# PEER feed-forward: dense expert block count raised from 28 to 32, with a fourth share buffer, a second dot-output scratch area and reworked block, bank and weighing schedules

A Trainium2 kernel in raw Bass, reviewed for correctness before it was run.

## The reference

~~~python
import jax, jax.numpy as jnp
from jax import lax
import numpy as np
D_MODEL = 2048
BATCH = 1
SEQ = 256
DEPTH = 1
RMS_EPS = 1e-6
ATTN_HEADS = 16
ATTN_HEAD_DIM = 128
Q_LORA = 512
KV_LORA = 256
IDX_HEADS = 16
IDX_DIM = 64
INDEX_TOPK = 256
Q_BLOCK = 128
SSM_EXPAND = 2
SSM_INNER = SSM_EXPAND * D_MODEL
SSM_HEAD_DIM = 64
SSM_HEADS = SSM_INNER // SSM_HEAD_DIM
SSM_GROUPS = 8
SSM_HEADS_PER_GROUP = SSM_HEADS // SSM_GROUPS
SSM_STATE = 128
SSM_CONV = 4
SSM_CONV_DIM = SSM_INNER + 2 * SSM_GROUPS * SSM_STATE
SSM_CHUNK = 256
PEER_HEADS = 8
PEER_NKEYS = 128
PEER_EXPERTS = PEER_NKEYS * PEER_NKEYS
PEER_KEY_DIM = 128
PEER_TOPK = 16
PEER_BLOCK = 128
IN_WIDTHS = (Q_LORA, KV_LORA, IDX_DIM, IDX_HEADS, SSM_INNER, SSM_CONV_DIM, SSM_HEADS, D_MODEL, D_MODEL)
IN_WIDTH = sum(IN_WIDTHS)
IN_OFFSETS = tuple(int(o) for o in np.cumsum(IN_WIDTHS)[:-1])
kernel_name = "hybrid_dsa_mamba2_peer_block"
def rms_norm(x, g):
    xf = x.astype(jnp.float32)
    y = xf * lax.rsqrt(jnp.mean(xf * xf, axis=-1, keepdims=True) + RMS_EPS)
    return (y * g.astype(jnp.float32)).astype(x.dtype)
def to_blocks(a, blk):
    b, s = a.shape[:2]
    return a.reshape(b, s // blk, blk, *a.shape[2:]).swapaxes(0, 1)
def from_blocks(a):
    nb, b, blk = a.shape[:3]
    return a.swapaxes(0, 1).reshape(b, nb * blk, *a.shape[3:])
def sparse_attention(q, k, v, q_idx, k_idx, w_idx):
    b, s = q.shape[:2]
    k_top = min(INDEX_TOPK, s // 4)
    n_blk = s // Q_BLOCK
    s_pos = jnp.arange(s)
    scale = ATTN_HEAD_DIM ** -0.5
    idx_scale = IDX_DIM ** -0.5
    def block(args):
        t0, qb, qib, wib = args
        t_pos = t0 + jnp.arange(Q_BLOCK)
        logits = jnp.einsum('bqhd,bsd->bqhs', qib, k_idx)
        score = jnp.einsum('bqhs,bqh->bqs', jax.nn.relu(logits), wib).astype(jnp.float32) * idx_scale
        causal = s_pos[None, :] <= t_pos[:, None]
        score = jnp.where(causal[None], score, -jnp.inf)
        _, sel = lax.top_k(score, k_top)
        kg = jax.vmap(lambda kk, ii: kk[ii])(k, sel)
        vg = jax.vmap(lambda vv, ii: vv[ii])(v, sel)
        att = jnp.einsum('bqhd,bqkhd->bqhk', qb, kg).astype(jnp.float32) * scale
        valid = sel <= t_pos[None, :, None]
        att = jnp.where(valid[:, :, None, :], att, -jnp.inf)
        p = jax.nn.softmax(att, axis=-1).astype(vg.dtype)
        return jnp.einsum('bqhk,bqkhd->bqhd', p, vg)
    t0s = jnp.arange(n_blk) * Q_BLOCK
    out = lax.map(block, (t0s, to_blocks(q, Q_BLOCK), to_blocks(q_idx, Q_BLOCK), to_blocks(w_idx, Q_BLOCK)))
    return from_blocks(out)
def ssd_scan(xs, dt, a_neg, bm, cm):
    b, s = xs.shape[:2]
    pad = (-s) % SSM_CHUNK
    n_c = (s + pad) // SSM_CHUNK
    def chunks(a):
        a = jnp.pad(a, [(0, 0), (0, pad)] + [(0, 0)] * (a.ndim - 2))
        return a.reshape(b, n_c, SSM_CHUNK, *a.shape[2:]).swapaxes(0, 1)
    causal = jnp.tril(jnp.ones((SSM_CHUNK, SSM_CHUNK), bool))
    def step(state, inp):
        xc, dtc, bc, cc = inp
        cum = jnp.cumsum(dtc * a_neg, axis=1)
        diff = cum[:, :, None, :] - cum[:, None, :, :]
        decay = jnp.exp(jnp.where(causal[None, :, :, None], diff, -jnp.inf))
        cb = jnp.repeat(jnp.einsum('btgn,bsgn->btsg', cc, bc), SSM_HEADS_PER_GROUP, axis=-1)
        y_intra = jnp.einsum('btsh,bshp->bthp', cb * decay * dtc[:, None, :, :], xc)
        ch = jnp.repeat(cc, SSM_HEADS_PER_GROUP, axis=2)
        bh = jnp.repeat(bc, SSM_HEADS_PER_GROUP, axis=2)
        y_inter = jnp.einsum('bthn,bhpn->bthp', ch, state) * jnp.exp(cum)[..., None]
        w_end = jnp.exp(cum[:, -1:, :] - cum) * dtc
        new_state = state * jnp.exp(cum[:, -1, :])[:, :, None, None] + jnp.einsum('bsh,bshn,bshp->bhpn', w_end, bh, xc)
        return new_state, y_intra + y_inter
    state0 = jnp.zeros((b, SSM_HEADS, SSM_HEAD_DIM, SSM_STATE), jnp.float32)
    _, y = lax.scan(step, state0, (chunks(xs), chunks(dt), chunks(bm), chunks(cm)))
    return y.swapaxes(0, 1).reshape(b, n_c * SSM_CHUNK, SSM_HEADS, SSM_HEAD_DIM)[:, :s]
def mamba2_mixer(z, xbc, dt_raw, conv_w, conv_b, dt_bias, a_log, d_skip, g_ssm):
    b, s = z.shape[:2]
    xbc = lax.conv_general_dilated(xbc, conv_w[:, None, :], window_strides=(1,), padding=[(SSM_CONV - 1, 0)],
                                   dimension_numbers=('NWC', 'WIO', 'NWC'), feature_group_count=SSM_CONV_DIM) + conv_b
    xbc = jax.nn.silu(xbc)
    xs, bm, cm = jnp.split(xbc, [SSM_INNER, SSM_INNER + SSM_GROUPS * SSM_STATE], axis=-1)
    xs = xs.reshape(b, s, SSM_HEADS, SSM_HEAD_DIM).astype(jnp.float32)
    bm = bm.reshape(b, s, SSM_GROUPS, SSM_STATE).astype(jnp.float32)
    cm = cm.reshape(b, s, SSM_GROUPS, SSM_STATE).astype(jnp.float32)
    dt = jax.nn.softplus(dt_raw.astype(jnp.float32) + dt_bias.astype(jnp.float32))
    a_neg = -jnp.exp(a_log.astype(jnp.float32))
    y = ssd_scan(xs, dt, a_neg, bm, cm)
    y = y + d_skip.astype(jnp.float32)[:, None] * xs
    y = y.reshape(b, s, SSM_INNER) * jax.nn.silu(z.astype(jnp.float32))
    yg = y.reshape(b, s, SSM_GROUPS, SSM_INNER // SSM_GROUPS)
    yg = yg * lax.rsqrt(jnp.mean(yg * yg, axis=-1, keepdims=True) + RMS_EPS)
    y = yg.reshape(b, s, SSM_INNER) * g_ssm.astype(jnp.float32)
    return y.astype(z.dtype)
def peer_ffn(h, w_peer_q, peer_keys, peer_u, peer_v):
    b, s, _ = h.shape
    q = (h @ w_peer_q).reshape(b, s, PEER_HEADS, 2, PEER_KEY_DIM)
    sc = jnp.einsum('bshcd,hckd->bshck', q, peer_keys).astype(jnp.float32)
    s1, i1 = lax.top_k(sc[..., 0, :], PEER_TOPK)
    s2, i2 = lax.top_k(sc[..., 1, :], PEER_TOPK)
    cand_s = (s1[..., :, None] + s2[..., None, :]).reshape(b, s, PEER_HEADS, PEER_TOPK * PEER_TOPK)
    cand_i = (i1[..., :, None] * PEER_NKEYS + i2[..., None, :]).reshape(b, s, PEER_HEADS, PEER_TOPK * PEER_TOPK)
    top_s, pos = lax.top_k(cand_s, PEER_TOPK)
    eid = jnp.take_along_axis(cand_i, pos, axis=-1)
    gate = jax.nn.softmax(top_s, axis=-1).astype(h.dtype)
    def block(args):
        hb, eb, gb = args
        u = peer_u[eb]
        act = jax.nn.gelu(jnp.einsum('bthkd,btd->bthk', u, hb), approximate=False)
        vv = peer_v[eb]
        return jnp.einsum('bthk,bthkd->btd', gb * act, vv)
    out = lax.map(block, (to_blocks(h, PEER_BLOCK), to_blocks(eid, PEER_BLOCK), to_blocks(gate, PEER_BLOCK)))
    return from_blocks(out)
def hybrid_layer(x, g_norm1, w_in, g_cq, g_ckv, w_uq, w_ukv, g_qn, g_kn, w_iq, w_o_attn,
                 conv_w, conv_b, dt_bias, a_log, d_skip, g_ssm, w_o_ssm, w_out,
                 g_norm2, w_peer_q, peer_keys, peer_u, peer_v):
    b, s, _ = x.shape
    h = rms_norm(x, g_norm1)
    proj = h @ w_in
    c_q, c_kv, k_idx, w_idx, z, xbc, dt_raw, gate_a, gate_b = jnp.split(proj, IN_OFFSETS, axis=-1)
    cq = rms_norm(c_q, g_cq)
    ckv = rms_norm(c_kv, g_ckv)
    q = rms_norm((cq @ w_uq).reshape(b, s, ATTN_HEADS, ATTN_HEAD_DIM), g_qn)
    kv = (ckv @ w_ukv).reshape(b, s, ATTN_HEADS, 2 * ATTN_HEAD_DIM)
    k = rms_norm(kv[..., :ATTN_HEAD_DIM], g_kn)
    v = kv[..., ATTN_HEAD_DIM:]
    q_idx = (cq @ w_iq).reshape(b, s, IDX_HEADS, IDX_DIM)
    attn = sparse_attention(q, k, v, q_idx, k_idx, w_idx * IDX_HEADS ** -0.5)
    y_a = attn.reshape(b, s, ATTN_HEADS * ATTN_HEAD_DIM) @ w_o_attn
    y_b = mamba2_mixer(z, xbc, dt_raw, conv_w, conv_b, dt_bias, a_log, d_skip, g_ssm) @ w_o_ssm
    mixed = jax.nn.sigmoid(gate_a) * y_a + jax.nn.sigmoid(gate_b) * y_b
    x = x + mixed @ w_out
    x = x + peer_ffn(rms_norm(x, g_norm2), w_peer_q, peer_keys, peer_u, peer_v)
    return x
def setup_inputs(seed: int = 0) -> dict:
    key = jax.random.key(seed)
    ks = jax.random.split(key, 26)
    L = DEPTH
    f32 = jnp.float32
    def nrm(k, shape, fan_in):
        return jax.random.normal(k, shape, f32) * (fan_in ** -0.5)
    def gain(k, n):
        return 1.0 + 0.02 * jax.random.normal(k, (L, n), f32)
    dt0 = jnp.exp(jax.random.uniform(ks[13], (L, SSM_HEADS), f32, minval=float(np.log(1e-3)), maxval=float(np.log(1e-1))))
    return {
        "x": jax.random.normal(ks[0], (BATCH, SEQ, D_MODEL), f32),
        "g_norm1": gain(ks[1], D_MODEL),
        "w_in": nrm(ks[2], (L, D_MODEL, IN_WIDTH), D_MODEL),
        "g_cq": gain(ks[3], Q_LORA),
        "g_ckv": gain(ks[4], KV_LORA),
        "w_uq": nrm(ks[5], (L, Q_LORA, ATTN_HEADS * ATTN_HEAD_DIM), Q_LORA),
        "w_ukv": nrm(ks[6], (L, KV_LORA, ATTN_HEADS * 2 * ATTN_HEAD_DIM), KV_LORA),
        "g_qn": gain(ks[7], ATTN_HEAD_DIM),
        "g_kn": gain(ks[8], ATTN_HEAD_DIM),
        "w_iq": nrm(ks[9], (L, Q_LORA, IDX_HEADS * IDX_DIM), Q_LORA),
        "w_o_attn": nrm(ks[10], (L, ATTN_HEADS * ATTN_HEAD_DIM, D_MODEL), ATTN_HEADS * ATTN_HEAD_DIM),
        "conv_w": nrm(ks[11], (L, SSM_CONV, SSM_CONV_DIM), SSM_CONV),
        "conv_b": 0.02 * jax.random.normal(ks[12], (L, SSM_CONV_DIM), f32),
        "dt_bias": dt0 + jnp.log(-jnp.expm1(-dt0)),
        "a_log": jnp.log(jax.random.uniform(ks[14], (L, SSM_HEADS), f32, minval=1.0, maxval=16.0)),
        "d_skip": 1.0 + 0.1 * jax.random.normal(ks[15], (L, SSM_HEADS), f32),
        "g_ssm": gain(ks[16], SSM_INNER),
        "w_o_ssm": nrm(ks[17], (L, SSM_INNER, D_MODEL), SSM_INNER),
        "w_out": nrm(ks[18], (L, D_MODEL, D_MODEL), D_MODEL),
        "g_norm2": gain(ks[19], D_MODEL),
        "w_peer_q": nrm(ks[20], (L, D_MODEL, PEER_HEADS * 2 * PEER_KEY_DIM), D_MODEL),
        "peer_keys": nrm(ks[21], (L, PEER_HEADS, 2, PEER_NKEYS, PEER_KEY_DIM), PEER_KEY_DIM),
        "peer_u": nrm(ks[22], (L, PEER_EXPERTS, D_MODEL), D_MODEL),
        "peer_v": nrm(ks[23], (L, PEER_EXPERTS, D_MODEL), PEER_HEADS),
    }
def reference(x, g_norm1, w_in, g_cq, g_ckv, w_uq, w_ukv, g_qn, g_kn, w_iq, w_o_attn,
              conv_w, conv_b, dt_bias, a_log, d_skip, g_ssm, w_o_ssm, w_out,
              g_norm2, w_peer_q, peer_keys, peer_u, peer_v):
    for layer in range(DEPTH):
        x = hybrid_layer(x, g_norm1[layer], w_in[layer], g_cq[layer], g_ckv[layer], w_uq[layer], w_ukv[layer],
                         g_qn[layer], g_kn[layer], w_iq[layer], w_o_attn[layer],
                         conv_w[layer], conv_b[layer], dt_bias[layer], a_log[layer], d_skip[layer], g_ssm[layer],
                         w_o_ssm[layer], w_out[layer], g_norm2[layer], w_peer_q[layer], peer_keys[layer],
                         peer_u[layer], peer_v[layer])
    return x
_drawn_inputs = setup_inputs
def setup_inputs(seed=0):
    import zlib
    import numpy as np
    out = dict(_drawn_inputs(seed))
    spreads = {}
    factors = {'g_cq': 3.142,
     'g_ckv': 5.605,
     'g_qn': 6.281,
     'g_kn': 7.519,
     'g_ssm': 16.726,
     'conv_b': 3.958,
     'g_norm2': 7.468}
    for name, (base, spread) in spreads.items():
        noise = np.random.default_rng([zlib.crc32(name.encode()), seed]).standard_normal(out[name].shape)
        drawn = base * np.exp(spread * noise) if base else spread * noise
        out[name] = __import__('jax').numpy.asarray(drawn.astype(out[name].dtype))
    for name, factor in factors.items():
        out[name] = (out[name] * factor).astype(out[name].dtype)
    return out
~~~

## The kernel before

This version passed the check below.

Parts that the change does not touch are left out, as marked.

~~~python
from contextlib import ExitStack
import concourse.bass as bass
from concourse import mybir
ALU = mybir.AluOpType
ACT = mybir.ActivationFunctionType
AX = mybir.AxisListType
F32 = mybir.dt.float32
F32R = mybir.dt.float32r
I32 = mybir.dt.int32
BF16 = mybir.dt.bfloat16
U32 = mybir.dt.uint32
P = 128
BANK = 512
PIECE_KC = 2
RING = 4
AHEAD = RING - 1
U_RING = 4
V_RING = 8
GROUP = 32
DENSE = 28
DENSE_HEAD = 16
DENSE_TAIL = 8
TURN = 4
HOT = 8
HOT_RING = 4
CHUNK = 16
NEG = -1.0e30
FAR = 3.0e38
TAKEN = -3.4e38
EPS = 1e-6
RSQRT_MAGIC = float(0x5F3759DF)
class Steps:
    def __init__(self, eng, sem):
        self.eng, self.sem, self.n, self.offset = eng, sem, 0, 0
    def mark(self, instruction):
        instruction.then_inc(self.sem, 1)
        self.n += 1
        return self.n
    def wait(self, n=None):
        self.eng.wait_ge(self.sem, self.offset + (self.n if n is None else n))
    def wait_apart(self, passed):
# ... lines 42 to 47 left out
    def leave(self, trips):
        assert self.n - self.start == self.per, (self.n - self.start, self.per)
        self.n, self.offset = self.start + self.per * (trips + self.first), 0
def hybrid_block(nc, x, g_norm1, w_in, g_cq, g_ckv, w_uq, w_ukv, g_qn, g_kn, w_iq, w_o_attn,
                 conv_w, conv_b, dt_bias, a_log, d_skip, g_ssm, w_o_ssm, w_out,
                 g_norm2, w_peer_q, peer_keys, peer_u, peer_v, out):
    T, D = x.shape[1], x.shape[2]
    NT = T // P
    KC = D // P
    QL, KVL = g_cq.shape[1], g_ckv.shape[1]
    HD = g_qn.shape[1]
    HEADS = w_uq.shape[2] // HD
    IDXH = 16
    IDXD = w_iq.shape[2] // IDXH
    TOPK = T // 4
    SH = dt_bias.shape[1]
    INNER = g_ssm.shape[1]
    SG = 8
    GH = SH // SG
    SHD = INNER // SH
    CONVD = conv_w.shape[2]
    CC = CONVD // P
    XC = INNER // P
    TAPS = conv_w.shape[1]
    PH = peer_keys.shape[1]
    NK = peer_keys.shape[3]
    PK = 16
    assert NT == 2 and D == 4 * BANK and HD == P and NK == P and SG * BANK == INNER
    c_cq = 0
    c_ckv = c_cq + QL
# ... lines 78 to 84 left out
    KP = KC // PIECE_KC
# ... lines 86 to 89 left out
    J = 4
    J_P = 2 + 2 + KP
    n_ya = n_attn + (J - 1) * J_P + 4
    n_ssm = n_ya + 4 * KP
    YA_EARLY = 2 * (J - 1)
    YA_ORDER = [(b, k) for ks in (range(YA_EARLY), range(YA_EARLY, KP)) for b in range(2) for k in ks]
    YA_ORDER += [(b, k) for b in (2, 3) for k in range(KP)]
    G_P = 4 * KP
# ... lines 98 to 123 left out
    COLS = 5 * CC + KC + XC + (QL + KVL) // P + 2 + KC
# ... lines 125 to 211 left out
    cum_dram = nc.dram_tensor("cum_dram", (SG, GH * T), F32, kind="Internal").ap()
    UNITS = NT * PH
    top[0] = r_after_y
    x1 = sb("x1", [P, NT, D])
    r_keys = top[0]
    keys = sb("keys", [P, 2 * PH, P])
    top[0] = r_keys
    h2 = sb("h2", [P, NT, D])
    keys_t = sb("keys_t", [P, 2 * PH, NK])
    r_late = top[0]
    top[0] = r_bc
    gain2 = sb("gain2", [P, D])
# ... lines 224 to 229 left out
    r_sc_first = top[0]
    sc_first = sb("sc_first", [P, 2 * PH, NK])
    top_v = sb("top_v", [P, 2, 2, PK])
    top_i = sb("top_i", [P, 2, 2, PK], U32)
# ... lines 234 to 247 left out
    share_s = sb("share_s", [P, 2, PK // 4, 4])
    gm_s = sb("gm_s", [P, 2, PK // 4, 4])
    gate_m = sb("gate_m", [P, UNITS, PK])
    iota_k = sb("iota_k", [P, NK])
    iota_ki = sb("iota_ki", [P, NK], I32)
    iota_n = sb("iota_n", [P, NK])
    assert top[0] <= r_after_y
    FIRST_DENSE = (NK - DENSE) * NK
    PICKS = PH * PK
    x1_dram = nc.dram_tensor("x1_dram", (T, D), F32, kind="Internal").ap()
    assert NT * PICKS == UNITS * PK
    top[0] = r_after_y
    dense_head = sb("dense_head", [P, DENSE_HEAD, T])
    assert top[0] <= r_keys
    top[0] = r_sc_first
    dense_tail = sb("dense_tail", [P, DENSE_TAIL, T])
    assert top[0] <= r_sc_first + 2 * PH * NK * 4
    top[0] = r_columns
    dense_last = sb("dense_last", [P, DENSE - DENSE_HEAD - DENSE_TAIL, T])
    assert top[0] <= r_act
    dense_parts = ((dense_head, 0), (dense_tail, DENSE_HEAD), (dense_last, DENSE_HEAD + DENSE_TAIL))
    def dense_a(b, tokens):
        for part_a, first in reversed(dense_parts):
            if b >= first:
                return part_a[:, b - first, tokens]
    top[0] = r_after_bc
    h2_t = sb("h2_t", [P, KC, T])
    r_dense = top[0]
    dense_raw = sb("dense_raw", [P, 2, D])
    top[0] = r_after_bc
    x1_back = sb("x1_back", [P, NT, D])
    top[0] = r_dense
    hot = sb("hot", [P, HOT_RING, HOT, NK])
    top[0] = r_keys + NT * D * 4
    r_keys_t = top[0]
    u_t = sb("u_t", [P, 2, TURN * P])
    dot_junk = sb("dot_junk", [P, D], BF16)
    top[0] = r_keys
    hot_gate = sb("hot_gate", [P, 2, CHUNK, DENSE])
    top[0] = r_late
    pick_hl = sb("pick_hl", [P, 2, UNITS * PK], U32)
    pick_hlf = sb("pick_hlf", [P, 2, UNITS * PK])
    pick_t = sb("pick_t", [P, 6, P])
    assert top[0] <= r_late + 2 * PH * NK * 4
    top[0] = r_late
    assert r_dense + HOT_RING * HOT * NK * 4 <= r_sc_first
    sc = [sc_first, sb("sc_last", [P, 2 * PH, NK])]
    v_eid = sb("v_eid", [P, UNITS, PK // 4, 4], U32)
    weight = sb("weight", [P, 2, PK // 4, 4, GROUP])
    top[0] = r_ident_end
    cand = sb("cand", [P, 2, PK, PK])
    pick = sb("pick", [P, 2, PK, PK])
    assert top[0] <= r_consts
    top[0] = r_act
    u_slots = sb("u_slots", [P, U_RING, D])
    r_v = top[0]
    v_slots = sb("v_slots", [P, V_RING, D])
    assert (r_conv - r_v) % (4 * D) == 0
    assert r_v == r_act + 2 * KC * T * 4 and 2 * D * 4 == RING * PIECE_KC * BANK * 4
    assert U_RING * D * 4 <= 2 * KC * T * 4
    assert top[0] <= r_after_bc and most[0] <= nc.sbuf_usable_end, most[0]
    with ExitStack() as ctx:
        def sem(name):
            return ctx.enter_context(nc.semaphore(name))
        acc = [ctx.enter_context(nc.psum_tensor(f"acc{i}", [P, 2, BANK], F32)) for i in "AB"]
        A, B = acc
        small = ctx.enter_context(nc.psum_tensor("small", [P, 2, BANK], F32))
        pair_d = ctx.enter_context(nc.psum_tensor("pair_d", [P, 2, BANK], F32))
# ... lines 316 to 418 left out
        J_AD = 3
        J_U, J_ACT, J_DVE = 12, 4, 8
        sf_act_j, sf_dve_j = IDXH, U_first + 4 + 1
        U_ssm = U_attn + J * J_U
        G_U, G_ACT, G_DVE = 4, 2, 2
# ... lines 424 to 433 left out
        N_CONSTS = 3
        CQ_AT = (4, 5)
        BC0_AT = (4, 9, 14)
        POOL_SPLITS = KP + 3
        FIRST_TOP = KP
        TOP_TICKS = 6
        X1_AT = (4, 5)
        SCORES_AT = 0
        LEAD = PK + 3
# ... lines 443 to 446 left out
        V_IN_U = PK * (UNITS - 1)
        FIRST_V_AT = (PK - 3, PK - 1)
        V_PAIRS = V_IN_U - 4
# ... lines 450 to 454 left out
            return v_groups(r if r < V_IN_U else r + U_RING)
        def v_slot(n):
            if V_IN_U <= n < V_IN_U + U_RING:
                return u_slots[:, n - V_IN_U, :]
            return v_slots[:, v_ring(n) % V_RING, :]
        def v_landing(n):
            if V_IN_U <= n < V_IN_U + U_RING:
                return u_landed[n - V_IN_U], (PK * UNITS // U_RING + 1) * 16
            return v_landed[v_ring(n) % V_RING], (v_ring(n) // V_RING + 1) * 16
        U_TURNS = D // (TURN * P)
        CHUNKS = T // CHUNK
        HOTS = CHUNK // HOT
        U_AT, PICKS_AT, CHUNKS_AT, DENSE_V_AT = 1, 27, 28, 36
        MERGE_DOT, GATE_DOT, WEIGH_DOT = 149, 132, 135
        CHUNKS_EACH = 2
        assert CHUNKS_EACH * HOTS == HOT_RING
        def u_before(period):
            n = period - U_AT
            return min(max(n + (n > 13), 0), DENSE)
        def dense_u(period):
            return range(u_before(period), u_before(period + 1))
        def v_halves(period):
            n = 3 * (period - DENSE_V_AT)
            return range(min(max(n, 0), NT * DENSE), min(max(n + 3, 0), NT * DENSE))
        assert u_before(PICKS_AT + 1) == DENSE and v_halves(58) == v_halves(4 * UNITS)
        def gate_bank(c):
            return ((small, pair_d) if c < CHUNKS // 2 else (A, B))[c % 4 // 2][:, c % 2, :]
        def spread(u):
            for n in range(4):
                for i in range(4):
                    g = (i + n) % 4
                    lanes, tokens = slice(i * GROUP, (i + 1) * GROUP), slice(g * GROUP, (g + 1) * GROUP)
                    yield v_eid[lanes, u, :, g], eid[tokens, u, 4 * i:4 * i + 4]
        def gate_loads(trips, k):
            gates = range(2 * KP, 3 * KP)
            return (trips * sum(m % RING == k % RING for m in gates)
                    + sum(m % RING == k % RING and m <= k for m in gates))
        class At:
            def __init__(self, k, index=0, per=0):
                self.k, self.index, self.per = k, index, per
            def plus(self, n):
                return At(self.k + n, self.index, self.per)
            def count(self, add=0):
                return self.index * self.per + (self.k + add) if self.per else self.k + add
            def landed(self):
                loads, per = self.k // RING + 1, self.per // RING
                loads += min(max(self.k // RING + 1 - KP // RING, 0), KP // RING)
                if self.per == G_P:
                    trip, k = divmod(self.k - n_ssm, G_P)
# ... lines 504 to 515 left out
        def _(sp):
            for t in range(NT):
                sp.dma_start(x_sb[:, t, :], x[0, t * P:(t + 1) * P, :]).then_inc(x_landed[t], 16)
            def piece(n, local, w, row0, col0, width=BANK):
                slot = local % RING
                if not (isinstance(n, int) and n < RING):
                    sp.wait_ge(lo_split, n - RING + 1)
                src = w[0, bass.ds(row0, PIECE_KC * P), bass.ds(col0, width)]
                sp.dma_start(w_raw[:, slot, :, 0:width],
                             src.rearrange("(k p) n -> p k n", p=P)).then_inc(raw_landed[slot], 16)
            def full_block(n, local, w, col0, width=BANK):
                for j in range(KP):
                    piece(n + j, local + j, w, j * PIECE_KC * P, col0, width)
            def gate_block(n, local, g):
                for j in range(KP):
                    slot = (local + j) % RING
                    sp.wait_ge(lo_split, n + j - RING + 1)
                    half = BANK // 2
                    for b in range(2):
                        src = w_in[0, j * PIECE_KC * P:(j + 1) * PIECE_KC * P,
                                   bass.ds(g * half + (c_gate + b * D), half)]
                        sp.dma_start(w_raw[:, slot, :, b * half:(b + 1) * half],
                                     src.rearrange("(k p) n -> p k n", p=P)).then_inc(raw_landed[slot], 16)
            full_block(n_first, 0, w_in, c_cq, QL)
            for j in range(KP):
# ... lines 541 to 585 left out
            for i in range(DENSE):
                if i >= 2:
                    sp.wait_ge(ut_full, U_TURNS * (i - 1))
                dense_block(peer_u, i)
            sp.wait_ge(ut_used, U_TURNS * DENSE)
            sp.wait_ge(spilled, 16 * NT)
            for t in range(NT):
                sp.dma_start(x1_back[:, t, :], x1_dram[t * P:(t + 1) * P, :]).then_inc(x1_landed, 16)
            sp.wait_ge(hot_used, CHUNKS * HOTS)
            for i in range(DENSE):
                if i >= 2:
# ... lines 597 to 606 left out
        def _(pool):
# ... lines 608 to 686 left out
            def gather_u(u, k):
                n = PK * u + k
                if n >= U_RING:
                    pool.wait_ge(u_free, n - U_RING + 1)
                    pool.sem_inc(pool_passed, 1)
                pool.indirect_dma_start(u_slots[:, n % U_RING, :], None, peer_u[0],
                                        bass.IndirectOffsetOnAxis(ap=eid[:, u, k:k + 1], axis=0),
                                        bounds_check=FIRST_DENSE - 1, oob_is_err=False).then_inc(u_landed[n % U_RING], 16)
            def gather_v(n):
# ... lines 696 to 703 left out
                if V_IN_U <= n < V_IN_U + U_RING:
                    pool.wait_ge(u_free, PK * UNITS - U_RING + n - V_IN_U + 1)
                    pool.sem_inc(pool_passed, 1)
                elif n >= V_RING:
# ... lines 708 to 745 left out
        def _(act):
            def split(at):
                slot = at.k % RING
                act.wait_ge(raw_landed[slot], at.landed())
                if at.per or at.k >= RING:
                    act.wait_ge(w_used, at.count(1 - RING))
                w = width_of(at)
                act.activation(w_hi[:, slot, :, 0:w], w_raw[:, slot, :, 0:w], ACT.Copy).then_inc(hi_split, 1)
            def tick(at):
                if at.per or at.k + AHEAD < n_all:
# ... lines 756 to 911 left out
            act.wait_ge(cum_turned, 1)
            act.activation(cum_heads[:, :], pair_d[0:SH, 0, 0:T], ACT.Copy, scale=-1.0).then_inc(cum_copied, 1)
            act.wait_ge(cum_copied, 1)
            act.dma_start(cum_dram.rearrange("g (h t) -> (g h) t", h=GH), cum_heads[:, :]).then_inc(cum_stored, 16)
# ... lines 916 to 1027 left out
            def spread_blocks():
                for g in range(4):
                    for i in range(4):
                        yield slice(i * GROUP, (i + 1) * GROUP), slice(g * GROUP, (g + 1) * GROUP), g, slice(4 * i, 4 * i + 4)
            def spread_gates(u):
                act.wait_ge(scaled, u + 1)
# ... lines 1034 to 1037 left out
            def unit_gelu(u):
                if u:
                    spread_gates(u)
                act.wait_ge(u_free, PK * (u + 1))
                for lanes, tokens, g, picks in spread_blocks():
                    ins = act.activation(gelu_s[lanes, u % 2, :, g], dots[tokens, u % 2, picks], ACT.Gelu)
                ins.then_inc(gelued, 1)
            def selected(u):
                for v in top_units(u):
                    unit_softmax(v)
            def copy_h2(r):
                act.wait_ge(h2_turned, r + 1)
                act.activation(h2_t[:, 2 * r:2 * r + 2, :].rearrange("p c t -> p (c t)"), small[:, r % 2, :],
                               ACT.Copy).then_inc(h2_copied, 1)
            def dense_block(b):
                for c in range(U_TURNS):
                    n = U_TURNS * b + c
                    act.wait_ge(ut_full, n + 1)
                    if n >= 2:
                        act.wait_ge(ut_used, n - 1)
                    act.activation(u_t[:, n % 2, :], small[:, n % 2, :], ACT.Copy).then_inc(ut_copied, 1)
                act.wait_ge(ut_used, U_TURNS * (b + 1))
                act.activation(dense_a(b, slice(0, T)), pair_d[:, 0, b % 2 * T:(b % 2 + 1) * T], ACT.Gelu).then_inc(d_taken, 1)
            def dense_blocks(period):
                for b in dense_u(period):
                    dense_block(b)
            def copy_picks():
                act.wait_ge(picks_turned, 1)
                act.activation(pick_t[:, 0:4, :].rearrange("p c t -> p (c t)"), small[:, 0, :],
                               ACT.Copy).then_inc(picks_back, 1)
                act.activation(pick_t[:, 4:6, :].rearrange("p c t -> p (c t)"), small[:, 1, 0:T],
                               ACT.Copy).then_inc(picks_back, 1)
            def hot_of(j):
                if j == 0:
                    act.wait_ge(iota_ready, 1)
                    act.wait_ge(picks_back, 2)
                if j >= HOT_RING:
                    act.wait_ge(hot_used, j - HOT_RING + 1)
                for i in range(HOT):
                    t, token = (HOT * j + i) // P, (HOT * j + i) % P
                    ins = act.activation(hot[:, j % HOT_RING, i, :], iota_k[:, :], ACT.Square,
# ... lines 1079 to 1083 left out
            def hots(period):
                first = (period - CHUNKS_AT) * CHUNKS_EACH * HOTS
                if 0 <= first < CHUNKS * HOTS:
                    for j in range(first, first + HOT_RING - 1):
                        hot_of(j)
            for g in range(4):
                lanes = slice(g * GROUP, (g + 1) * GROUP)
                act.activation(block_ident[lanes, :], ident[lanes, lanes], ACT.Copy)
            spread_gates(0)
            unit_softmax(1)
            unit_gelu(0)
            spread_ids(1)
            act.wait_ge(w_used, n_all)
            for r in range(KC // 2):
                copy_h2(r)
            act.wait_ge(spilled, 16 * NT)
            for u in range(UNITS):
                for q in range(4):
                    if q == 3 and u + 1 < UNITS:
                        unit_gelu(u + 1)
                    if 4 * u + q == PICKS_AT:
                        copy_picks()
                    dense_blocks(4 * u + q)
                    if u and top_units(u):
                        spread_part(top_units(u), q)
                    hots(4 * u + q)
                    if q == 1:
                        selected(u + 1)
        @block.vector
        def _(dve):
            steps = Steps(dve, dve_step)
            def split(at):
                slot = at.k % RING
                dve.wait_ge(hi_split, at.count(1))
                w = width_of(at)
                dve.tensor_tensor(w_lo[:, slot, :, 0:w], w_raw[:, slot, :, 0:w], w_hi[:, slot, :, 0:w].bitcast(F32),
                                  ALU.subtract).then_inc(lo_split, 1)
            def tick(at):
                if at.per or at.k + AHEAD < n_all:
                    split(at.plus(AHEAD))
            def step(instruction):
                steps.mark(instruction)
# ... lines 1126 to 1135 left out
            RSQRT_STEPS = 3 + 3 * 3
# ... lines 1137 to 1151 left out
            CONV_STEPS = 4 * (TAPS - 2)
# ... lines 1153 to 1176 left out
            for n in range(2 * KP + 1):
# ... lines 1178 to 1189 left out
                if n == 2 * KP - 1:
# ... lines 1191 to 1205 left out
                    dve.wait_ge(acc_free_dve, 3)
                    dve.tensor_tensor(sp[:, 1, :], sp[:, 1, :], sp[:, 0, :], ALU.min).then_inc(sp_in, 1)
            for b in range(2):
                dve.wait_ge(acc_free_act, b + 1)
# ... lines 1210 to 1348 left out
            with dve.Fori(0, SG) as g:
# ... lines 1350 to 1352 left out
                def delays(first, n):
                    for i in range(first, first + n):
                        dve.scalar_tensor_tensor(mix_t[:, i, 0:2 * P], cum_row[:, i, :], per_head_g[:, 0, i:i + 1],
                                                 past[:, 0:2 * P], ALU.add, ALU.min)
                        dve.scalar_tensor_tensor(mix_t[:, i, 2 * P:3 * P], cum_row[:, i, P:2 * P],
                                                 per_head_g[:, 1, i:i + 1], past[:, 2 * P:3 * P],
                                                 ALU.add, ALU.min).then_inc(delayed, 1)
                for k in range(KP):
                    tick(at(k))
# ... lines 1362 to 1387 left out
                for t in range(NT):
                    dve.wait_ge(skip_ready, g * NT + (t + 1))
                    dve.tensor_tensor(y_skip[:, t, :], y_skip[:, t, :], pair_d[:, t, :], ALU.add).then_inc(y_taken, 1)
                for t in range(NT):
                    dve.wait_ge(y_taken, g * NT + (t + 1))
# ... lines 1393 to 1421 left out
            for n in range(4 * KP):
# ... lines 1423 to 1428 left out
                if k == KP - 1:
                    done(dve, At(n_wout + n))
                    if b == 0:
                        dve.wait_ge(late_landed[0], 16 * NT)
                    cols = slice(b * BANK, (b + 1) * BANK)
                    dve.tensor_tensor(x1[:, :, cols], x1[:, :, cols], (A, B)[b % 2][:, :, :],
                                      ALU.add).then_inc(acc_free_dve, 1)
            def top_experts(units, between):
                t, h, n = units[0] // PH, units[0] % PH, len(units)
                now = slice(units[0] % 8, units[0] % 8 + n)
                all_units = slice(units[0], units[0] + n)
                def wait():
                    steps.wait_apart(dve_passed)
                def best16(k, vals, idxs, tables):
                    e = slice(8 * k, 8 * k + 8)
                    for v, tb in zip(vals, tables):
                        steps.mark(dve.max(v[:, e], tb))
                    wait()
                    for v, ix, tb in zip(vals, idxs, tables):
# ... lines 1448 to 1482 left out
                                                 top_f[:, u, :, :].unsqueeze(2).broadcast_to([P, 2, PK, PK]), ALU.mult))
                wait()
                for u in range(n):
                    for c in range(2):
                        steps.mark(dve.tensor_reduce(part[:, c, u, :], (cand, pick)[u][:, c, :, :], AX.X, ALU.add))
                between()
                wait()
                dve.scalar_tensor_tensor(eid[:, all_units, :], part[:, 0, 0:n, :], float(NK), part[:, 1, 0:n, :],
                                         ALU.mult, ALU.add).then_inc(unit_ids, n)
            def some_dots(u, first, n):
                for k in range(first, first + n):
                    i = PK * u + k
                    dve.wait_ge(u_landed[i % U_RING], (i // U_RING + 1) * 16)
                    slot = u_slots[:, i % U_RING, :]
                    if i == PK:
                        dve.wait_ge(small_free_act, sf_act_l + 4 + 4 * NT)
                    if i >= PK:
                        dve.wait_ge(u_free, i)
                    dve.tensor_tensor_reduce(dot_junk[:, :] if i >= PK else slot, slot, h2[:, u // PH, :], 1.0, 0.0,
                                             ALU.mult, ALU.add, dots[:, u % 2, k:k + 1]).then_inc(u_free, 1)
                    after_dot(i)
            def scale_gates(units):
                n = slice(units[0], units[-1] + 1)
                dve.wait_ge(gate_exp, units[-1] + 1)
                dve.wait_ge(unit_ids, units[-1] + 1)
                step(dve.reciprocal(g_inv[:, n], g_sum[:, n]))
                step(dve.tensor_tensor(gate[:, n, :], gate[:, n, :],
                                       g_inv[:, n].unsqueeze(2).broadcast_to([P, len(units), PK]), ALU.mult))
                dve.scalar_tensor_tensor(gate_m[:, n, :], eid[:, n, :], float(FIRST_DENSE), gate[:, n, :],
                                         ALU.is_lt, ALU.mult).then_inc(scaled, len(units))
            def weights_of(u):
                dve.wait_ge(gelued, u + 1)
                dve.tensor_tensor(share_s[:, u % 2, :, :], gelu_s[:, u % 2, :, :], gm_s[:, u % 2, :, :],
                                  ALU.mult).then_inc(shared, 1)
                if u >= 2:
                    dve.wait_ge(v_free, 4 * (u - 1))
                dve.wait_ge(shared, u + 1)
# ... lines 1520 to 1523 left out
            def merge_first():
                dve.wait_ge(v_free, 4 * PH)
                dve.wait_ge(x1_landed, 16 * NT)
                add_first()
# ... lines 1528 to 1532 left out
            def merge_dense():
                dve.wait_ge(dense_used, DENSE)
                dve.wait_ge(merged, 2)
                add_first()
            def picks_of():
                ids = eid[:, :, :].rearrange("p u k -> p (u k)")
                steps.mark(dve.tensor_scalar(pick_hl[:, 0, :], ids, 7, None, ALU.logical_shift_right))
                step(dve.tensor_scalar(pick_hl[:, 1, :], ids, NK - 1, None, ALU.bitwise_and))
                steps.mark(dve.tensor_scalar(pick_hlf[:, 0, :], pick_hl[:, 0, :], -float(NK - DENSE), None, ALU.add))
                step(dve.tensor_scalar(pick_hlf[:, 1, :], pick_hl[:, 1, :], -1.0, None, ALU.mult))
                dve.sem_inc(picks_ready, 1)
            def gates_of(k):
                now = slice(CHUNK * k % P, CHUNK * k % P + CHUNK)
                t = CHUNK * k // P
                hg = hot_gate[:, k % 2, :, :]
                if k == 0:
                    dve.wait_ge(picks_back, 2)
                if k >= 2:
                    dve.wait_ge(hot_used, HOTS * (k - 1))
                step(dve.tensor_tensor(hg, pick_t[:, t, now].unsqueeze(2).broadcast_to([P, CHUNK, DENSE]),
                                       iota_k[:, 0:DENSE].unsqueeze(1).broadcast_to([P, CHUNK, DENSE]), ALU.is_equal))
                dve.tensor_tensor(hg, hg, pick_t[:, 4 + t, now].unsqueeze(2).broadcast_to([P, CHUNK, DENSE]),
                                  ALU.mult).then_inc(hot_gated, 1)
            def last_hot_of(j):
                t, first = HOT * j // P, HOT * j % P
                if j < HOT_RING:
                    dve.wait_ge(ut_full, U_TURNS * DENSE)
                if j >= HOT_RING:
                    dve.wait_ge(hot_used, j - HOT_RING + 1)
                dve.tensor_tensor(hot[:, j % HOT_RING, :, :],
                                  pick_t[:, 2 + t, first:first + HOT].unsqueeze(2).broadcast_to([P, HOT, NK]),
                                  iota_n[:, :].unsqueeze(1).broadcast_to([P, HOT, NK]),
                                  ALU.is_equal).then_inc(hot_made, 1)
            def weigh_dense(c):
                if c == 0:
                    dve.wait_ge(d_taken, DENSE)
                dve.wait_ge(hot_used, HOTS * (c + 1))
                tokens = slice(CHUNK * c, CHUNK * (c + 1))
                gates = gate_bank(c)[:, 0:CHUNK * DENSE].rearrange("p (t b) -> p b t", b=DENSE)
                for a, first in dense_parts:
                    some = a[:, :, tokens]
                    dve.tensor_tensor(some, some, gates[:, first:first + a.shape[1], :], ALU.mult).then_inc(a_ready, 1)
            def after_dot(i):
                n = i - GATE_DOT
                if n >= 0 and n % 2 == 0 and n // 2 < CHUNKS:
                    if n == 0:
                        dve.wait_ge(iota_ready, 2)
                    gates_of(n // 2)
                n = i - GATE_DOT - 2
                if n >= 0 and n % 4 == 0 and n // 4 < CHUNKS // CHUNKS_EACH:
                    last_hot_of(n + HOT_RING - 1)
                n = i - WEIGH_DOT
                if n >= 0 and n % 2 == 0 and n // 2 < CHUNKS:
                    weigh_dense(n // 2)
                if i == MERGE_DOT:
                    merge_first()
            def merge_last():
                for c in range(4):
                    dve.wait_ge(summed, c + 1)
                    cols = x1_back[:, 1, c * BANK:(c + 1) * BANK]
                    dve.tensor_tensor(cols, cols, (small, pair_d)[c // 2][:, c % 2, :], ALU.add).then_inc(merged, 1)
            def next_tick():
                if ticked[0] < 4 * KP:
                    tick(At(n_pq + ticked[0]))
                    ticked[0] += 1
            ticked = [0]
            for n in range(FIRST_TOP + 1):
                next_tick()
                if n < 2:
                    x1_turn(6 + n)
                if n == 2:
                    dve.wait_ge(x1_squared, 4 * NT)
# ... lines 1605 to 1610 left out
                if 3 <= n < 3 + NT:
                    t = n - 3
                    dve.scalar_tensor_tensor(h2[:, t, :], x1[:, t, :], rstd[:, t:t + 1], gain2[:, :],
                                             ALU.mult, ALU.mult).then_inc(h2_ready, 1)
            top_experts([0], next_tick)
# ... lines 1616 to 1640 left out
            for u in range(1, UNITS):
                some_dots(u, 0, 4)
                if u >= 2:
                    weights_of(u - 1)
                    if top_units(u - 1) and not last_top(u - 1):
                        scale_gates(top_units(u - 1))
                dotted = [4]
# ... lines 1648 to 1661 left out
        def _(pe):
# ... lines 1663 to 1922 left out
            for n in range(4 * KP):
# ... lines 1924 to 1926 left out
                if k == 0:
                    pe.wait_ge(acc_free_dve, af_dve_l + max(b - 1, 0))
                pieces(At(n_wout + b * KP), range(k, k + 1), BANK, (A, B)[b % 2])
                if n + 2 < KP:
# ... lines 1931 to 1966 left out
            def turn_h2(r):
                if r >= 2:
                    pe.wait_ge(h2_copied, r - 1)
                for i in range(2):
                    for t in range(NT):
                        ins = transpose_to(small[:, r % 2, i * T + t * P:i * T + (t + 1) * P],
                                           h2[:, t, (2 * r + i) * P:(2 * r + i + 1) * P])
                ins.then_inc(h2_turned, 1)
            def dense_dots(b):
                def turn_u(c):
                    n = U_TURNS * b + c
                    if n >= 2:
                        pe.wait_ge(ut_copied, n - 1)
                    for i in range(TURN):
                        first = (TURN * c + i) * P
                        ins = transpose_to(small[:, n % 2, i * P:(i + 1) * P], dense_raw[:, b % 2, first:first + P])
                    ins.then_inc(ut_full, 1)
                pe.wait_ge(dense_landed[b % 2], (b // 2 + 1) * 16)
                turn_u(0)
                for c in range(U_TURNS):
                    n = U_TURNS * b + c
                    if c + 1 < U_TURNS:
                        turn_u(c + 1)
                    pe.wait_ge(ut_copied, n + 1)
                    if c == 0 and b >= 2:
                        pe.wait_ge(d_taken, b - 1)
                    for i in range(TURN):
                        kc = TURN * c + i
                        ins = pe.matmul(pair_d[:, 0, b % 2 * T:(b % 2 + 1) * T], u_t[:, n % 2, i * P:(i + 1) * P],
                                        h2_t[:, kc, :], start=kc == 0, stop=kc == KC - 1)
                    ins.then_inc(ut_used, 1)
            def turn_picks():
                pe.wait_ge(picks_ready, 1)
                pe.wait_ge(scaled, UNITS)
                pe.wait_ge(ut_copied, U_TURNS * u_before(PICKS_AT))
                for c in range(2):
                    for t in range(NT):
                        at = (NT * c + t) * P
                        transpose_to(small[:, 0, at:at + P], pick_hlf[:, c, t * PICKS:(t + 1) * PICKS])
                for t in range(NT):
                    ins = transpose_to(small[:, 1, t * P:(t + 1) * P],
                                       gate[:, t * PH:(t + 1) * PH, :].rearrange("p u k -> p (u k)"))
                ins.then_inc(picks_turned, 1)
            def dense_gates(c):
                if c == 0:
                    pe.wait_ge(d_taken, DENSE)
                    pe.wait_ge(picks_back, 2)
                if c == CHUNKS // 2:
                    pe.wait_ge(merged, 2)
                if c >= 4:
                    pe.wait_ge(a_ready, len(dense_parts) * (c - 3))
                pe.wait_ge(hot_gated, c + 1)
                o = gate_bank(c)
                for j in range(HOTS * c, HOTS * (c + 1)):
# ... lines 2021 to 2024 left out
                    for i in range(HOT):
                        n = (HOT * j + i) % CHUNK
                        ins = pe.matmul(o[:, n * DENSE:(n + 1) * DENSE], hot[:, j % HOT_RING, i, :],
                                        hot_gate[:, c % 2, n, :], start=True, stop=True)
                    ins.then_inc(hot_used, 1)
            def dense_sums(i, t):
                if t == 0:
                    if i == 0:
                        pe.wait_ge(a_ready, len(dense_parts) * CHUNKS)
                    pe.wait_ge(dense_landed[i % 2], (DENSE // 2 + i // 2 + 1) * 16)
                for c in range(4):
                    ps = ((A, B), (small, pair_d))[t][c // 2]
                    ins = pe.matmul(ps[:, c % 2, :], dense_a(i, slice(t * P, (t + 1) * P)),
                                    dense_raw[:, i % 2, c * BANK:(c + 1) * BANK],
                                    start=t == 0 and i == 0, stop=t == 0 and i == DENSE - 1, skip_group_check=True)
                if t == NT - 1:
                    ins.then_inc(dense_used, 1)
            def beside(period):
                if period == 0:
# ... lines 2044 to 2046 left out
                    pe.wait_ge(h2_copied, KC // 2)
                if period == PICKS_AT:
                    turn_picks()
                    pe.wait_ge(picks_back, 2)
                for b in dense_u(period):
                    dense_dots(b)
                for c in range(CHUNKS_EACH * (period - CHUNKS_AT), CHUNKS_EACH * (period - CHUNKS_AT + 1)):
                    if 0 <= c < CHUNKS:
                        dense_gates(c)
                for n in v_halves(period):
                    dense_sums(n // NT, n % NT)
            pe.wait_ge(small_free_act, sf_act_l + 4 + 4 * NT)
            for u in range(UNITS):
                t, h = u // PH, u % PH
                pe.wait_ge(weighed, u + 1)
                if u == PH:
                    pe.wait_ge(a_ready, len(dense_parts) * (CHUNKS // 2))
                for q in range(4):
                    n = PK * u + 4 * q
# ... lines 2066 to 2081 left out
_INS = ["x", "g_norm1", "w_in", "g_cq", "g_ckv", "w_uq", "w_ukv", "g_qn", "g_kn", "w_iq", "w_o_attn",
        "conv_w", "conv_b", "dt_bias", "a_log", "d_skip", "g_ssm", "w_o_ssm", "w_out",
        "g_norm2", "w_peer_q", "peer_keys", "peer_u", "peer_v"]
_OUTS = [((1, 256, 2048), "float32")]
def kernel(**inputs):
# ... lines 2087 to 2092 left out
    for name in _INS:
        a = _np.ascontiguousarray(inputs[name])
        arrays[f"in_{name}_dram"] = a
        args.append(nc.dram_tensor(f"in_{name}_dram", a.shape, _mybir.dt.from_np(a.dtype), kind="ExternalInput").ap())
    for i, (shape, dtype) in enumerate(_OUTS):
        dt = _mybir.dt.from_np(_np.dtype(dtype))
        args.append(nc.dram_tensor(f"out_{i}_dram", shape, dt, kind="ExternalOutput").ap())
# ... lines 2100 to 2104 left out
~~~

## The change

The change handles four more key blocks of experts with dense matmuls in place of row gathers, raising `DENSE` to 32. Shares of the last four blocks go into `dense_late`, which reuses the space of `dot_junk`. They therefore stay in both banks of `pair_d` until the first 128 dots are done, and later dots write their unused products to `late_junk`. The pace of dense blocks per period and the dots after which chunks are weighed are adjusted to fit.

~~~diff
--- before.py
+++ after.py
@@ -16,11 +16,12 @@
 AHEAD = RING - 1
 U_RING = 4
 V_RING = 8
 GROUP = 32
-DENSE = 28
+DENSE = 32
 DENSE_HEAD = 16
 DENSE_TAIL = 8
+DENSE_LATE = 4
 TURN = 4
 HOT = 8
 HOT_RING = 4
 CHUNK = 16
@@ -262,11 +263,15 @@
     top[0] = r_sc_first
     dense_tail = sb("dense_tail", [P, DENSE_TAIL, T])
     assert top[0] <= r_sc_first + 2 * PH * NK * 4
     top[0] = r_columns
-    dense_last = sb("dense_last", [P, DENSE - DENSE_HEAD - DENSE_TAIL, T])
+    dense_last = sb("dense_last", [P, DENSE - DENSE_HEAD - DENSE_TAIL - DENSE_LATE, T])
     assert top[0] <= r_act
-    dense_parts = ((dense_head, 0), (dense_tail, DENSE_HEAD), (dense_last, DENSE_HEAD + DENSE_TAIL))
+    top[0] = r_keys + NT * D * 4 + 2 * TURN * P * 4
+    dense_late = sb("dense_late", [P, DENSE_LATE, T])
+    assert top[0] <= r_late
+    dense_parts = ((dense_head, 0), (dense_tail, DENSE_HEAD), (dense_last, DENSE_HEAD + DENSE_TAIL),
+                   (dense_late, DENSE - DENSE_LATE))
     def dense_a(b, tokens):
         for part_a, first in reversed(dense_parts):
             if b >= first:
                 return part_a[:, b - first, tokens]
@@ -280,9 +285,13 @@
     hot = sb("hot", [P, HOT_RING, HOT, NK])
     top[0] = r_keys + NT * D * 4
     r_keys_t = top[0]
     u_t = sb("u_t", [P, 2, TURN * P])
+    assert top[0] == r_keys + NT * D * 4 + 2 * TURN * P * 4
     dot_junk = sb("dot_junk", [P, D], BF16)
+    top[0] = r_keys + 2 * CHUNK * DENSE * 4
+    late_junk = sb("late_junk", [P, D], BF16)
+    assert r_keys + 2 * CHUNK * DENSE * 4 + 2 * D <= r_keys + D * 4
     top[0] = r_keys
     hot_gate = sb("hot_gate", [P, 2, CHUNK, DENSE])
     top[0] = r_late
     pick_hl = sb("pick_hl", [P, 2, UNITS * PK], U32)
@@ -469,15 +478,17 @@
         CHUNKS_EACH = 2
         assert CHUNKS_EACH * HOTS == HOT_RING
         def u_before(period):
             n = period - U_AT
-            return min(max(n + (n > 13), 0), DENSE)
+            return min(max(n + min(max(n, 0) // 5, 5), 0), DENSE)
         def dense_u(period):
             return range(u_before(period), u_before(period + 1))
         def v_halves(period):
             n = 3 * (period - DENSE_V_AT)
             return range(min(max(n, 0), NT * DENSE), min(max(n + 3, 0), NT * DENSE))
         assert u_before(PICKS_AT + 1) == DENSE and v_halves(58) == v_halves(4 * UNITS)
+        def u_bank(b):
+            return pair_d[:, 1 if 0 <= b - (DENSE - DENSE_LATE) < 2 else 0, b % 2 * T:(b % 2 + 1) * T]
         def gate_bank(c):
             return ((small, pair_d) if c < CHUNKS // 2 else (A, B))[c % 4 // 2][:, c % 2, :]
         def spread(u):
             for n in range(4):
@@ -1055,10 +1066,13 @@
                     act.wait_ge(ut_full, n + 1)
                     if n >= 2:
                         act.wait_ge(ut_used, n - 1)
                     act.activation(u_t[:, n % 2, :], small[:, n % 2, :], ACT.Copy).then_inc(ut_copied, 1)
+                if b < DENSE - DENSE_LATE:
+                    take_shares(b)
+            def take_shares(b):
                 act.wait_ge(ut_used, U_TURNS * (b + 1))
-                act.activation(dense_a(b, slice(0, T)), pair_d[:, 0, b % 2 * T:(b % 2 + 1) * T], ACT.Gelu).then_inc(d_taken, 1)
+                act.activation(dense_a(b, slice(0, T)), u_bank(b), ACT.Gelu).then_inc(d_taken, 1)
             def dense_blocks(period):
                 for b in dense_u(period):
                     dense_block(b)
             def copy_picks():
@@ -1103,8 +1117,12 @@
                         unit_gelu(u + 1)
                     if 4 * u + q == PICKS_AT:
                         copy_picks()
                     dense_blocks(4 * u + q)
+                    if 4 * u + q == PICKS_AT:
+                        act.wait_ge(u_free, PK * PH)
+                        for b in range(DENSE - DENSE_LATE, DENSE):
+                            take_shares(b)
                     if u and top_units(u):
                         spread_part(top_units(u), q)
                     hots(4 * u + q)
                     if q == 1:
@@ -1497,9 +1515,9 @@
                     if i == PK:
                         dve.wait_ge(small_free_act, sf_act_l + 4 + 4 * NT)
                     if i >= PK:
                         dve.wait_ge(u_free, i)
-                    dve.tensor_tensor_reduce(dot_junk[:, :] if i >= PK else slot, slot, h2[:, u // PH, :], 1.0, 0.0,
+                    dve.tensor_tensor_reduce(slot if i < PK else dot_junk[:, :] if i < PK * PH else late_junk[:, :], slot, h2[:, u // PH, :], 1.0, 0.0,
                                              ALU.mult, ALU.add, dots[:, u % 2, k:k + 1]).then_inc(u_free, 1)
                     after_dot(i)
             def scale_gates(units):
                 n = slice(units[0], units[-1] + 1)
@@ -1580,11 +1598,11 @@
                     gates_of(n // 2)
                 n = i - GATE_DOT - 2
                 if n >= 0 and n % 4 == 0 and n // 4 < CHUNKS // CHUNKS_EACH:
                     last_hot_of(n + HOT_RING - 1)
-                n = i - WEIGH_DOT
-                if n >= 0 and n % 2 == 0 and n // 2 < CHUNKS:
-                    weigh_dense(n // 2)
+                for c in range(CHUNKS):
+                    if i == WEIGH_DOT + 2 * c + (min(2, MERGE_DOT - WEIGH_DOT - 2 * c) if c < CHUNKS // 2 else 0):
+                        weigh_dense(c)
                 if i == MERGE_DOT:
                     merge_first()
             def merge_last():
                 for c in range(4):
@@ -1987,13 +2005,13 @@
                     n = U_TURNS * b + c
                     if c + 1 < U_TURNS:
                         turn_u(c + 1)
                     pe.wait_ge(ut_copied, n + 1)
-                    if c == 0 and b >= 2:
-                        pe.wait_ge(d_taken, b - 1)
+                    if c == 0 and b >= 2 and b - (DENSE - DENSE_LATE) not in (0, 1):
+                        pe.wait_ge(d_taken, b - 1 if b < DENSE - DENSE_LATE else b - 3)
                     for i in range(TURN):
                         kc = TURN * c + i
-                        ins = pe.matmul(pair_d[:, 0, b % 2 * T:(b % 2 + 1) * T], u_t[:, n % 2, i * P:(i + 1) * P],
+                        ins = pe.matmul(u_bank(b), u_t[:, n % 2, i * P:(i + 1) * P],
                                         h2_t[:, kc, :], start=kc == 0, stop=kc == KC - 1)
                     ins.then_inc(ut_used, 1)
             def turn_picks():
                 pe.wait_ge(picks_ready, 1)
~~~

## The check

The check is the build for the chip, then a run in the instruction-level simulator with its race detector on. The run must end, and the outputs must be finite and agree with the reference within bounds. The ways it can end:

A. it passes
B. a data race: two accesses to the same memory (SBUF, PSUM or DRAM) that nothing orders, a PSUM bank conflict among them
C. a semaphore race: a wait that different increments can meet, or an increment or clear that is not ordered with a wait and can change what the wait sees
D. deadlock or hang: instructions wait on each other for ever, whether the build finds the cycle, the simulator stops, or the run times out
E. NaN or inf turns up in an output or on the way
F. wrong values: finite, but they differ from the reference by more than the check allows
G. a read of memory that was never written or still holds another tile's data, or an access out of bounds
H. the build refuses the kernel: no space, an operand or instruction that the hardware rules do not allow, or a check of the builder such as low-precision accumulation
I. the chip stops the program with an error

## The review, before the run

**SBUF layout (safe).**
- `dense_late` covers r_keys+20480 to r_keys+24576. That is exactly `dot_junk`, ends at `r_late`, and is clear of `u_t`.
- `hot_gate` is now 2·16·32·4 = 4096 bytes. `late_junk` takes the next 4096 and ends at r_keys+8192, inside `h2[:, 0, :]`.

**`dense_late` against `dot_junk` (safe).** ACT runs `act.wait_ge(u_free, PK * PH)` before it writes. Dots 16..127 use `dot_junk` and dots from 128 use `late_junk`. `unit_gelu(7)` in the same period already waits for 128, so this wait adds no cycle.

**`late_junk` against `h2[:, 0]` (safe).** Dot 128 waits for `u_free` 128, so the last DVE read of token tile 0 is done. PE's `turn_h2` is in period 0. Earlier `weights_of` waits on `v_free` order it before dot 128.

**Counts (safe).**
- `u_before(27)` = 31 and `u_before(28)` = 32. Periods 5, 10, 15, 20 and 25 carry two blocks on both PE and ACT.
- `v_halves` ends in period 57, so both halves of the assertion hold.
- A gate chunk is 16·32 = 512 columns, exactly one bank.
- Visible `a_ready` waits use `len(dense_parts)`, now 4.
- `d_taken` still rises in block order to 32, which `dense_gates(0)` and `weigh_dense(0)` wait for.

**Weighing schedule (no cycle found).**
- Chunks 0..5 are weighed at dots 137, 139, … 147. Chunks 6 and 7 are both weighed at 149, before `merge_first`.
- `dense_gates(4)` needs `weigh_dense(0)` at 137. `gates_of(6)` at 144 needs `dense_gates(4)`.
- `gates_of(9)` at 150 needs `dense_gates(7)`, which needs `weigh_dense(3)` at 143.
- The hidden call site of `merge_dense` is a small deadlock risk, because dense sums now end three periods later.

**PSUM reuse by PE (safe).** Block 30 waits for `d_taken` 27 and block 31 for 28, so blocks 26 and 27 have left those columns. Blocks 28 and 29 use bank 1, which appears idle then. `dense_gates(0)` waits for all 32 takes.

**Bank 0 of `pair_d` while the late shares are taken (least trusted).**
- `u_bank` puts block 30 in bank 0 columns 0..255 and block 31 in bank 0 columns 256..511.
- Before the change, ACT took block b before it made any copy for block b+1. PE's first matmul of b+1 waits for such a copy through `pe.wait_ge(ut_copied, n + 1)`. A take and the next block's writes to the same bank were therefore ordered.
- Now all four takes come after the copies of block 31.
- `take_shares(30)` waits only for `ut_used` 4·31 = 124. The strongest earlier wait on ACT is before copy n = 127, where `act.wait_ge(ut_used, n - 1)` gives 126.
- Block 31 finishes at `ut_used` 128, so its turns 2 and 3 are not ordered before the take. In the other direction, PE's last wait is `ut_copied` 128, which ACT signals before any late take.
- Nothing therefore orders ACT's Gelu read of bank 0 for block 30 against PE's last eight matmuls into bank 0 for block 31.
- The overlap is likely in time too. After copy 127 PE still has four fp32 matmuls of 256 columns, while ACT has only two short takes from bank 1 before block 30.
- The columns are disjoint, but the Trainium skill's page "PSUM — Partial Sum Buffer" says a TensorE write and a ScalarE read of one bank and quadrant collide whatever the columns. Both accesses span all 128 partitions.
- Takes 28 and 29 are safe: `ut_used` 126 covers every write to bank 1. Take 31 waits for 128.
- Waiting for `U_TURNS * DENSE` before take 30 would close the gap.

**Numerics (safe).** The mask `eid < FIRST_DENSE`, the offset `NK - DENSE` and `iota_k[:, 0:DENSE]` all follow the new count. The bf16 scratch only receives unused products.

The main uncertainty is whether the detector works on whole banks or on bytes.

A 0.27, B 0.58, C 0.02, D 0.06, E 0.01, F 0.02, G 0.02, H 0.01, I 0.01

Forecast: B

## The result

The version failed with a data race.

~~~text
PsumBankConflict: PSUM bank conflict (core 0): Activation READ(pair_d) and the earlier PE WRITE(pair_d) both use PSUM bank 6, partitions 0-31, and nothing orders them: the earlier instruction is PE instruction #8907 and engine Activation is only synchronized with PE instructions through #8903. Two engines may not access one 2048-byte PSUM bank within the same 32-partition quadrant at the same time, reads included and whether or not their bytes overlap (here partitions 0-127 on PE and 0-127 on Activation): the bank is one single-ported RAM per partition and the hardware does not arbitrate. On trn2 the NEFF runs to completion and NRT reports TRAINIUM_NC_ERROR_TYPE_PSUM_COLLISION (NRT_EXEC_COMPLETED_WITH_ERR, code 1004), a colliding read can return corrupted data and a colliding Activation or DVE write is mostly dropped; measured for every pairing of a PE write, an Activation read or write and a DVE read or write in one block, clean across quadrants and across banks. Order the two with a semaphore wait, or put them on different banks. (neuron-cc's scheduler fences such pairs, in a pass concourse does not run; Tile serializes the accesses to each PSUM bank.)
Prior Instruction I-15353 :  PE Matmult out=[dt.float32@pair_d_set+256:[[1024, 128], [1, 256]]] in=[dt.float32@h2_t_160_set+2816:[[4096, 128], [1, 256]], dt.float32@u_t_164_set+384:[[1024, 128], [1, 128]]] start_tensor_calc=False stop_tensor_calc=False tile_size=(128, 128) tile_position=(0, 0)  update:S[ut_used]++1
Current Instruction I-5966 : ACT Activation wait:S[ut_used]>=124 out=[dt.float32@dense_late_159_set+512:[[1024, 128], [1, 256]]] in=[dt.float32@pair_d_set:[[1024, 128], [1, 256]], 0, 1, 0] func=ActivationFunctionType.Gelu  update:S[d_taken]++1
~~~

## The repair

A later version passed the same check. Against the failing version:

~~~diff
--- before.py
+++ after.py
@@ -1064,19 +1064,19 @@
                 for c in range(U_TURNS):
                     n = U_TURNS * b + c
                     act.wait_ge(ut_full, n + 1)
                     if n >= 2:
                         act.wait_ge(ut_used, n - 1)
                     act.activation(u_t[:, n % 2, :], small[:, n % 2, :], ACT.Copy).then_inc(ut_copied, 1)
                 if b < DENSE - DENSE_LATE:
                     take_shares(b)
             def take_shares(b):
-                act.wait_ge(ut_used, U_TURNS * (b + 1))
+                act.wait_ge(ut_used, U_TURNS * (b + 1 if b < DENSE - DENSE_LATE else DENSE))
                 act.activation(dense_a(b, slice(0, T)), u_bank(b), ACT.Gelu).then_inc(d_taken, 1)
             def dense_blocks(period):
                 for b in dense_u(period):
                     dense_block(b)
             def copy_picks():
                 act.wait_ge(picks_turned, 1)
                 act.activation(pick_t[:, 0:4, :].rearrange("p c t -> p (c t)"), small[:, 0, :],
                                ACT.Copy).then_inc(picks_back, 1)
                 act.activation(pick_t[:, 4:6, :].rearrange("p c t -> p (c t)"), small[:, 1, 0:T],
~~~

## Why

**The fault.** The change defers ACT's Gelu takes of the last four blocks. In `dense_block`, `if b < DENSE - DENSE_LATE:` skips `take_shares(b)` for blocks 28 to 31. A loop after `act.wait_ge(u_free, PK * PH)` takes them later. The wait in `take_shares` stayed as it was: `act.wait_ge(ut_used, U_TURNS * (b + 1))`.

`u_bank` puts block 30 in bank 0 of `pair_d`, columns 0 to 255, and block 31 in the same bank, columns 256 to 511.

**Why the old order held.** Before the change, ACT took block b before it made any copy for block b+1. PE's first matmul of b+1 waits for such a copy through `pe.wait_ge(ut_copied, n + 1)`. So the next block could not write the bank while the previous take was reading it. The wait on `U_TURNS * (b + 1)` was enough because no later block's dots could have started; its first transposes, into `small`, could.

**The message, decoded.**
- ACT's instruction waits for `S[ut_used]>=124`, reads `pair_d_set` and writes `dense_late_159_set+512`. That is 4·31, and 512 is two slots of 256, so it is the take of block 30.
- PE's instruction writes `pair_d_set+256`, so its block is odd and in bank 0. It reads `h2_t` at 2816 = 11·256, so `kc` is 11, and `u_t` at 384 = 3·128, so `i` is 3. With `kc = TURN * c + i`, `c` is 2.
- Older odd blocks of bank 0 were finished long before, so this is block 31. The matmul is the last of its turn 2 and raises `ut_used` to 127.

ACT's last waits on PE before the late takes belong to copy n = 127. `act.wait_ge(ut_used, n - 1)` gives 126, and `act.wait_ge(ut_full, n + 1)` gives 128. PE raises `ut_full` to 128 after the transposes of `turn_u(3)`, which it issues just before the four matmuls of turn 2. This fits the tool's numbers: synchronised through #8903, with #8907 four instructions later.

The matmuls of turns 2 and 3 of block 31 are therefore unordered with take 30. The columns are disjoint, but both accesses span 128 partitions of one bank.

Takes 28 and 29 were ordered, since their bank 1 was fully written by `ut_used` 120 and ACT had already waited for 126. Take 31 already waited for 128.

**The repair.** Its one changed line makes every late take wait for `U_TURNS * DENSE` = 128:

`act.wait_ge(ut_used, U_TURNS * (b + 1 if b < DENSE - DENSE_LATE else DENSE))`

At 128 every matmul of `dense_dots` has completed, so no dense dot can still be writing bank 0 when take 30 starts. This is a cure: it adds the missing order. In the other direction, `dense_gates(0)` already waits for `d_taken` to reach `DENSE` before PE writes gate columns.

No cycle arises. What block 31 awaits from ACT in `dense_dots` is `d_taken` 28 and counts of `ut_copied` up to 128, and ACT signals both earlier in its own order. The other wait there is for the block's load, `dense_landed`.

Only take 30 needed the stronger wait. For 28 and 29 it can add delay, and for 31 it changes nothing. The layout of `dense_late` over `dot_junk` is why the takes were deferred, but it, `late_junk`, the pace of `u_before` and the weighing schedule are not at fault, and the repair leaves them alone.

**Not settled.** The message does not show whether block 31's turn 3 had also run by the time of the read, nor how far the two accesses overlapped in time.

## On a chip

Yes, if the two accesses meet in time: the Trainium skill's page "PSUM — Partial Sum Buffer" says a TensorE write and a ScalarE read of one bank and quadrant collide even at disjoint columns, with error 1004 and possibly wrong data in the read. The shares of block 30 could then be corrupted. Whether they meet on a given chip run depends on timing and was not run.

## The review in hindsight

The forecast was right. It named the same ACT read, and a set of eight PE matmuls that includes the one in the message. The deciding step was to set the unchanged wait against the new position of the take: "`take_shares(30)` waits only for `ut_used` 4·31 = 124", while block 31 finishes at 128 in the same bank. The review also proposed the wait that the repair uses.

One detail is inexact. It calls `act.wait_ge(ut_used, n - 1)` the strongest earlier wait on ACT. The `ut_full` wait of the same copy reaches further along PE, past the transposes of `turn_u(3)`, which fits the tool's #8903. The set of unordered matmuls is the same eight.

Its timing remark pointed at the four matmuls of turn 3, while the tool named the last matmul of turn 2. That changes nothing in the verdict. Its closing doubt about whether the detector works on banks or bytes was too cautious, because the check's own list counts a PSUM bank conflict as a data race.

## What to carry to other kernels

When a read of PSUM is moved later in an engine's order, recount its waits: a count that was sufficient while the next block could not yet start may no longer cover the writes now issued before the read. Make the count for the whole bank and quadrant, including neighbours in other columns, not only for the columns that are read. Ordering that came from where an instruction stood, rather than from a wait that names it, can be lost when the instruction moves.
